# A change to a kernel

A Trainium2 kernel in raw Bass. Each change is traced through the code before it is run; then its result is given, and at the end why.

## The inputs

From the reference program:

~~~python
D_MODEL = 1024
BATCH = 1
SEQ = 256
DEPTH = 1
DEC_BATCH = 1
DEC_SEQ = 64
PAST_LEN = 256
CHUNK = 64
EPS = 1e-6
MLSTM_HEADS = 4
MLSTM_HEAD_DIM = D_MODEL // MLSTM_HEADS
MLSTM_WIDTH = MLSTM_HEADS * MLSTM_HEAD_DIM
CONV_W = 4
GMLP_GROUPS = 4
GMLP_WIDTH = D_MODEL
GMLP_GROUP_DIM = GMLP_WIDTH // GMLP_GROUPS
GMLP_CHUNK = 128
N_MEM = 256
MEM_HEADS = 4
MEM_HEAD_DIM = D_MODEL // MEM_HEADS
MEM_WIDTH = MEM_HEADS * MEM_HEAD_DIM
N_BRANCH = 3
N_GROUPS = 4
EXPERTS_PER_GROUP = 8
N_EXPERTS = N_GROUPS * EXPERTS_PER_GROUP
TOP_K = 2
D_EXPERT = 256
IN_COLS = 4 * MLSTM_WIDTH + 2 * MLSTM_HEADS + 2 * GMLP_WIDTH + MEM_WIDTH + N_BRANCH * D_MODEL
kernel_name = "hybrid_mlstm_gmlp_memattn_hmoe_step"
~~~

The reference program's inputs, by name, type and shape:

~~~text
x_prompt: float32 [1, 256, 1024]
x_sample: float32 [1, 64, 1024]
mem_prompt: float32 [1, 256, 1024]
cache_mem_k: float32 [1, 1, 256, 4, 256]
cache_mem_v: float32 [1, 1, 256, 4, 256]
state_mlstm_C: float32 [1, 1, 4, 256, 256]
state_mlstm_n: float32 [1, 1, 4, 256]
state_mlstm_m: float32 [1, 1, 4]
state_mlstm_conv: float32 [1, 1, 3, 2048]
norm_mix_g: float32 [1, 1024]
w_in: float32 [1, 1024, 10248]
mlstm_i_b: float32 [1, 4]
mlstm_f_b: float32 [1, 4]
mlstm_conv_w: float32 [1, 4, 2048]
mlstm_conv_b: float32 [1, 2048]
mlstm_norm_g: float32 [1, 1024]
gmlp_norm_g: float32 [1, 1024]
gmlp_norm_b: float32 [1, 1024]
gmlp_w_s: float32 [1, 4, 128, 128]
gmlp_b_s: float32 [1, 4, 128]
mem_norm_g: float32 [1, 1024]
w_mem_k: float32 [1, 1024, 1024]
w_mem_v: float32 [1, 1024, 1024]
w_br_mlstm: float32 [1, 1024, 1024]
w_br_gmlp: float32 [1, 1024, 1024]
w_br_mem: float32 [1, 1024, 1024]
w_out: float32 [1, 1024, 1024]
norm_moe_g: float32 [1, 1024]
w_router_group: float32 [1, 1024, 4]
b_router_group: float32 [1, 4]
w_router_expert: float32 [1, 1024, 32]
b_router_expert: float32 [1, 32]
w_exp_gate: float32 [1, 32, 1024, 256]
w_exp_up: float32 [1, 32, 1024, 256]
w_exp_down: float32 [1, 32, 256, 1024]
norm_final_g: float32 [1024]
~~~

## The kernel

This version passes the check below. Parts that the changes do not touch are left out, as marked.

~~~python
import numpy as np
from contextlib import ExitStack
import concourse.bass as bass
from concourse import mybir
FP32 = mybir.dt.float32
FP32R = mybir.dt.float32r
I32 = mybir.dt.int32
U32 = mybir.dt.uint32
ALU = mybir.AluOpType
ACT = mybir.ActivationFunctionType
AX = mybir.AxisListType
D = 1024
KC = D // 128
TP, TS = 256, 64
T = TP + TS
TILES = [(0, 128), (128, 128), (256, 64)]
H, HD = 4, 256
CW = 4
NMEM = 256
G, EPG, DE = 4, 8, 256
E = G * EPG
GW = EPG + 2
EPS = 1e-6
QSCALE = HD ** -0.5
RING = 2
UW = 2048
# ... lines 27 to 30 left out
SLOTS = 128
LEVELS = -(-T // SLOTS)
NS = 7
STREAM = []
# ... lines 35 to 38 left out
STREAM += [(E - 1, "D")]
# ... lines 40 to 46 stand in the diff
def make_steps():
# ... lines 48 to 55 left out
        for half in range(2):
# ... lines 57 to 170 left out
_seen = {("pj", "A"): 0, ("pj", "D"): 0, ("ms", "A"): 0, ("ms", "D"): 0, ("hx", "A"): 0, ("hx", "D"): 0}
# ... lines 172 to 181 left out
def build_kernel(nc, ins, outs):
    I, O = ins, outs
    ctx = ExitStack()
    with ctx:
        def sb(name, shape, dt=FP32):
            return ctx.enter_context(nc.sbuf_tensor(name, shape, dt))
        def sem(name):
            return ctx.enter_context(nc.semaphore(name))
# ... lines 190 to 193 left out
        def rounded(name, off, *dims):
            return nc.alloc_sbuf_tensor_at(name, [128, *dims], FP32R, offset=ARENA_AT + 4 * off, align_bytes=32)
        def at(off, *dims):
            n = int(np.prod(dims))
            assert off + n <= ARENA, (off, n)
            v = arena[:, off:off + n]
            if len(dims) == 2:
                v = v.rearrange("p (a b) -> p a b", b=dims[1])
            elif len(dims) == 3:
                v = v.rearrange("p (a b c) -> p a b c", b=dims[1], c=dims[2])
            elif len(dims) == 4:
                v = v.rearrange("p (a b c d) -> p a b c d", b=dims[1], c=dims[2], d=dims[3])
            return v
# ... lines 207 to 209 left out
        x_tm = at(region(3 * D), 3, D)
# ... lines 211 to 213 left out
        xs_tm = at(XS, 3, D)
# ... lines 215 to 218 left out
        BR0 = region(2 * KC * T)
# ... lines 220 to 223 left out
        SP0 = region(2 * 2 * UW)
# ... lines 225 to 245 left out
        B0 = place[0]
# ... lines 247 to 270 left out
        assert off[0] <= ARENA and off[0] - B0 >= 0, off[0]
        MIX0 = B0 + 3 * H * (HD + 2) + KC * T + 3 * HD + 2 * 2 * TS + 2 * 2 * (HD + 2)
# ... lines 273 to 294 stand in the diff
        weights = take(3, G * GW)
        one = [take(3, E) for _ in range(2)]
# ... lines 297 to 311 left out
        ident = sb("ident", [128, 128])
        iota = sb("iota", [128, E])
        slotno = sb("slotno", [128, SLOTS])
        iog = sb("iog", [128, 3, G])
        before = sb("before", [128, 128])
        onesr = sb("onesr", [4, TP])
        ones128 = sb("ones128", [128, 128])
        prT = sb("prT", [128, P_ALL])
# ... lines 320 to 330 left out
        nf_g = ws2[:, :, :].rearrange("p a b -> p (a b)")
# ... lines 332 to 337 left out
        ssx = sb("ssx", [128, 24])
        var = sb("var", [128, 24])
        sd = sb("sd", [128, 24])
        rs = sb("rs", [128, 24])
        nt = sb("nt", [128, 24])
# ... lines 343 to 352 left out
        more = sb("more", [1, 1], I32)
# ... lines 354 to 359 stand in the diff
        BANKS = {"pj": pj, "ms": ms, "hx": ms}
# ... lines 361 to 365 left out
        s_ss = sem("squares_summed")
        s_var = sem("variance")
        s_sd = sem("deviation")
        s_xs = sem("x_scaled")
        ready = {"pj": sem("pj_ready"), "ms": sem("ms_ready"), "hx": sem("hx_ready")}
        freed = {(r, e): sem(f"{r}_evacuated_{e}") for r in ("pj", "ms", "hx") for e in "AD"}
# ... lines 372 to 388 left out
        s_mix, s_wsT = sem("gate_used"), sem("wsT_masked")
# ... lines 390 to 396 stand in the diff
        u_hi, u_lo = sem("dense_unit_high"), sem("dense_unit_rest")
# ... lines 398 to 403 left out
        m_hi, m_lo, m_used = sem("unit_high"), sem("unit_rest"), sem("unit_used")
# ... lines 405 to 418 stand in the diff
            s = _by_name[name]
            return freed[s["ring"], s["eng"]], s["evacuated"]
        def until(engine, semaphore, value):
            if not isinstance(value, int) or value > 0:
                engine.wait_ge(semaphore, value)
# ... lines 424 to 428 left out
        def _(sp):
            for r0, name in ((P_MIX, "norm_mix_g"), (P_MEM, "mem_norm_g")):
                sp.dma_start(prows[r0:r0 + 8, :], I[name][0, :].rearrange("(c p) -> c p", p=128)).then_inc(s_gains, 16)
            for i in range(2):
                sp.dma_start(mem_tm[:, i, :], I["mem_prompt"][0, i * 128:(i + 1) * 128, :]).then_inc(s_mem[i], 16)
                src = I["w_mem_k"][0, i * (D // 2):(i + 1) * (D // 2), 0:256].rearrange("(k p) n -> p k n", p=128)
                dst = ringw[:, 0, i * (UW // 2):(i + 1) * (UW // 2)].rearrange("p (k n) -> p k n", n=256)
                sp.dma_start(dst, src).then_inc(unit_full[0] if i else u0_full, 16)
            def load_unit(lv, u):
                x, part = STREAM[u]
                if isinstance(lv, int) and u < NS:
                    if u == 0:
                        sp.wait_ge(*done("br", 0, 7))
                    elif u == 1:
                        sp.wait_ge(*done("gate", 1, 7))
                    elif u == 2:
                        sp.wait_ge(*done("br", 1, 7))
                        sp.wait_ge(s_gvout, 16)
# ... lines 447 to 454 stand in the diff
                    elif u == 6:
                        sp.wait_ge(s_logits, 1)
# ... lines 457 to 460 left out
                dst = raw_w[u % NS]
# ... lines 462 to 464 left out
                else:
                    k0 = 0 if part == "A" else 4
# ... lines 467 to 487 left out
            need = sp.value_load(more[0:1, 0:1], min_val=0, max_val=LEVELS - 1)
            with sp.If(need >= 1):
                with sp.Fori(1, LEVELS) as lv:
# ... lines 491 to 504 stand in the diff
            def project(s, out_rows, out_cols, pairs):
                for k, (l, r) in enumerate(pairs):
# ... lines 507 to 519 left out
            for s in STEPS:
# ... lines 521 to 712 left out
                elif kind == "sp":
# ... lines 714 to 717 left out
                    for i, (t0, n) in enumerate(TILES):
# ... lines 719 to 728 stand in the diff
                    mm(b[:, 0:3 * G], before[:, :], ohc, start=True, stop=False)
                    mm(b[:, G:3 * G], ones128[:, :], ohc[:, 0:2 * G], start=False, stop=False)
                    last = mm(b[:, 2 * G:3 * G], ones128[:, :], ohc[:, 0:G], start=False, stop=True)
                elif kind == "totals":
                    for i in range(3):
                        last = mm(b[:, 0:G], ones128[:, :], ohg[:, i, :], start=i == 0, stop=i == 2)
                last.then_inc(ready[s["ring"]], 1)
# ... lines 736 to 742 stand in the diff
                    pe.wait_ge(m_onehot, G * lv + g + 1)
                    b = pj[:, 0, :] if g else ms[:, 3, :]
                    for i in range(3):
                        last = mm(b[:, 2 * g:2 * g + 2], og[:, i, g, :], tokid[:, i, :], start=i == 0, stop=i == 2)
                    if g in (0, G - 1):
# ... lines 748 to 758 stand in the diff
                for half in range(2):
# ... lines 760 to 762 left out
            def slot_weights(lv):
                pe.wait_ge(s_pone, 1)
                until(pe, m_htl, E * lv)
                for g in range(G):
                    for part in range(2):
                        for i in range(3):
                            cs = slice(g * GW, (g + 1) * GW)
# ... lines 770 to 781 stand in the diff
                if part == "A":
# ... lines 783 to 798 stand in the diff
                              start=k0 + j == 0, stop=k0 == 4 and j == 11)
                last.then_inc(m_used, 1)
# ... lines 801 to 808 left out
            def down(lv, x):
                u, e = AT[x, "D"], x % EPG
                pe.wait_ge(m_lo, NU * lv + u + 1)
                if x < E - 1:
                    pe.wait_ge(m_htl, E * lv + x + 1)
# ... lines 814 to 820 stand in the diff
                        order = [(c, 0, wp) for c in range(2) for wp in range(2)] + [(c, 1, 0) for c in range(2)]
                    for j, (c, xp, wp) in enumerate(order):
                        if x == E - 1 and half == 0 and j == 4:
                            pe.wait_ge(m_htl, E * lv + x + 1)
                        last = mm(pj[:, 2 + half, :], hidT[:, x % 2, xp, c, :], w_r[u % NS][:, wp, c * D + half * 512:c * D + half * 512 + 512],
                                  start=e == 0 and j == 0, stop=e == EPG - 1 and j == 5)
# ... lines 827 to 849 stand in the diff
                    keep_busy(9)
                slot_rows_T(lv, 0)
                for x in range(E):
                    g, e = x // EPG, x % EPG
                    gate_up(lv, x, "A")
                    if x == 0:
                        slot_weights(lv)
                    if x:
                        hidden_T(lv, x - 1)
# ... lines 859 to 874 stand in the diff
            level(0)
            need = pe.value_load(more[0:1, 0:1], min_val=0, max_val=LEVELS - 1)
# ... lines 877 to 881 left out
        def _(act):
# ... lines 883 to 888 left out
            for r0, name in ((P_MOE, "norm_moe_g"), (P_HN, "mlstm_norm_g")):
                act.dma_start(prows[r0:r0 + 8, :], I[name][0, :].rearrange("(c p) -> c p", p=128)).then_inc(s_par2, 16)
# ... lines 891 to 896 stand in the diff
# ... lines 897 to 901 left out
            def first_unit_high(half, signal):
                cs = slice(half * (UW // 2), half * (UW // 2) + UW // 2)
# ... lines 904 to 917 left out
            for s in STEPS:
# ... lines 919 to 1070 left out
                elif kind == "sp":
# ... lines 1072 to 1077 left out
                    af(u_r[:, 0, c, :], uT[:, c, :], ACT.Copy).then_inc(s_uh, 1)
                elif kind == "br" and a[0] == 1:
                    c = a[1]
# ... lines 1081 to 1087 stand in the diff
                elif kind == "u":
# ... lines 1089 to 1094 left out
                elif kind == "res":
# ... lines 1096 to 1105 left out
                    act.wait_ge(*done("res", u, i))
                    act.wait_ge(s_ss, 5 + k)
# ... lines 1108 to 1114 stand in the diff
                elif kind == "lgt":
# ... lines 1116 to 1122 left out
                    unit_first_part(s["unit"] + RING)
# ... lines 1124 to 1133 stand in the diff
                if x == 0:
                    act.wait_ge(m_combined, lv + 1)
                af(sgh[:, x % 2, :], pj[:, x % 2, 0:DE], ACT.Silu, scale=comb[:, x // EPG, EPG:EPG + 1]).then_inc(m_silu, 1)
            def hidden_high(lv, x):
                act.wait_ge(m_ht, E * lv + x + 1)
# ... lines 1139 to 1155 stand in the diff
                for x in range(1, E + 1):
                    g, e = x // EPG, x % EPG
                    silu_gate(lv, x - 1)
                    if x == E:
# ... lines 1160 to 1171 stand in the diff
                    if x + 1 < E:
# ... lines 1173 to 1199 stand in the diff
        @block.vector
        def _(dve):
# ... lines 1202 to 1207 left out
            def refine(k, c0, c1, signal=None):
# ... lines 1209 to 1214 left out
                if signal is None:
# ... lines 1216 to 1234 stand in the diff
            v.memset(onesr[:, :], 1.0)
# ... lines 1236 to 1240 left out
            def slot_index(lv, k):
                dve.wait_ge(m_slot, 2 * lv + k + 1)
                if k == 0:
# ... lines 1244 to 1255 stand in the diff
            def rest(dst, x, high, count, value, signal):
                dve.wait_ge(count, value)
                v.tensor_tensor(dst, x, high, ALU.subtract).then_inc(signal, 1)
# ... lines 1259 to 1261 left out
            def conv(c):
# ... lines 1263 to 1265 left out
                for j in range(CW - 1):
                    ins = v.scalar_tensor_tensor(o, r[:, j:j + CONVW], prT[:, P_CW + 16 * j + c:P_CW + 16 * j + c + 1], o, ALU.mult, ALU.add)
# ... lines 1268 to 1273 left out
            for s in STEPS:
# ... lines 1275 to 1504 left out
                elif kind == "res":
                    u, i = a
                    n = TILES[i][1]
                    x_ = x_tm[0:n, i, u * 256:u * 256 + 256]
# ... lines 1509 to 1526 stand in the diff
                    v.tensor_scalar(var[:, 20:23], ssx[:, 20:23], 1.0 / D, EPS, ALU.mult, ALU.add).then_inc(s_var, 1)
# ... lines 1528 to 1535 left out
                elif kind == "lgt":
                    dve.wait_ge(s_logits, 1)
                    for i, (t0, n) in enumerate(TILES):
                        ins = v.scalar_tensor_tensor(lg[0:n, i, :], ms[0:n, 3, i * 64:i * 64 + G + E], rs[0:n, 20 + i:21 + i], wrb[0:n, :], ALU.mult, ALU.add)
# ... lines 1540 to 1547 left out
                elif kind == "ranks":
# ... lines 1549 to 1556 left out
                    for i in range(3):
                        ins = v.tensor_tensor(masked[:, i, :, :], lg[:, i, G:].rearrange("p (g e) -> p g e", e=EPG), ohg[:, i, :].unsqueeze(2).to_broadcast([128, G, EPG]), ALU.mult)
# ... lines 1559 to 1561 left out
                        ins = v.max(emax[:, i, :], elog[:, i, :])
# ... lines 1563 to 1568 stand in the diff
                    link(v.tensor_scalar(cnt[:, 1:2], cnt[:, 0:1], SLOTS + 0.5, None, ALU.is_ge))
# ... lines 1570 to 1603 left out
            def hidden(lv, x):
                dve.wait_ge(m_silu, E * lv + x + 1)
                until(dve, m_ht, E * lv + x - 1)
                v.scalar_tensor_tensor(hid[:, x % 2, :], pj[:, x % 2, DE:2 * DE], comb[:, x // EPG, x % EPG:x % EPG + 1], sgh[:, x % 2, :], ALU.mult, ALU.mult).then_inc(m_hid, 1)
            def hidden_rest(lv, x):
# ... lines 1609 to 1626 stand in the diff
                    unit_rest(lv, u)
                dve.wait_ge(m_comb, lv + 1)
                v.tensor_copy(comb[:, :, :].rearrange("p g e -> p (g e)"), ms[:, 0, 0:G * GW]).then_inc(m_combined, 1)
                dve.wait_ge(m_combined, lv + 1)
                for x in range(1, E + 1):
# ... lines 1632 to 1638 stand in the diff
                        slot_x_rest(lv, ROWS_AT[x - 1])
                    hidden_rest(lv, x - 1)
                    if x + 1 < E:
# ... lines 1642 to 1679 stand in the diff
        @block.gpsimd
        def _(pool):
# ... lines 1682 to 1689 left out
            g.affine_select(out=ident[:, :], in_=ident[:, :], compare_op=ALU.not_equal, fill=1.0, base=0, pattern=[[-1, 128]], channel_multiplier=1).then_inc(s_const, 1)
            g.memset(ones128[:, :], 1.0)
            g.iota(iota[:, :], pattern=[[1, E]], base=0, channel_multiplier=0, allow_small_or_imprecise_dtypes=True)
# ... lines 1693 to 1699 stand in the diff
            g.affine_select(out=sel[0:H, :, :], in_=sel[0:H, :, :], compare_op=ALU.not_equal, fill=1.0, base=0, pattern=[[-1, H], [0, 128]], channel_multiplier=1).then_inc(s_const, 1)
# ... lines 1701 to 1727 left out
            for s in STEPS:
# ... lines 1729 to 1773 left out
                elif kind == "c1" and a[2] == 1:
                    h, seq, _ = a
# ... lines 1776 to 1786 left out
                elif kind == "nT":
                    pool.wait_ge(*done("nT"))
                    for k, name in enumerate(("mlstm_n_prompt", "mlstm_n_sample")):
                        pool.dma_start(O[name][0, 0].rearrange("h (k p) -> (h k) p", p=128), nrow[2 * H * k:2 * H * k + 2 * H, :]).then_inc(s_nout, 16)
# ... lines 1791 to 1821 stand in the diff
            pool.wait_ge(s_c1out, 16 * H)
# ... lines 1823 to 1825 left out
INS = ["x_prompt", "x_sample", "mem_prompt", "cache_mem_k", "cache_mem_v", "state_mlstm_C", "state_mlstm_n", "state_mlstm_m", "state_mlstm_conv",
# ... lines 1827 to 1833 stand in the diff
def kernel(**inputs):
# ... lines 1835 to 1837 left out
    arrays, ins, outs = {}, {}, {}
    for name in INS:
        a = np.ascontiguousarray(inputs[name])
        arrays["in_" + name] = a
        ins[name] = nc.dram_tensor("in_" + name, a.shape, mybir.dt.from_np(a.dtype), kind="ExternalInput").ap()
    for name, shape in OUTS:
# ... lines 1844 to 1847 stand in the diff
~~~

## The check

Each version is built for the chip and then run in the instruction-level simulator with its race detector on. The run must end, and the outputs must be finite and agree with the reference within bounds. A version can fail by a data race, a semaphore race, a deadlock, NaN or inf, wrong values, a read of memory that it has not written, or a refusal by the build. The simulator fills memory that was never written with NaN and refuses most reads of bytes that still belong to an earlier tile.

## Change 1, to the kernel above

~~~diff
--- before.py
+++ after.py
@@ -40,7 +40,7 @@
 NU = len(STREAM)
 AT = {what: u for u, what in enumerate(STREAM)}
 ROWS_AT = {5: 1, 9: 2, 17: 3}
-OUTS_OF = [(0, 1, 2, 3, 4, 5)] * (G - 1) + [(0, 2, 4, 1, 3, 5)]
+NO_ROW = 512
 QK0, V0, O0, I0, F0, U0, GV0, MQ0, GATE0 = 0, 2048, 3072, 4096, 4100, 4104, 5128, 6152, 7176
 RES_ORDER = ((0, 1, 2), (0, 1, 2), (0, 1, 2), (2, 0, 1))
 P_MIX, P_MEM, P_MOE, P_HN, P_CW, P_CB, P_ALL = 0, 8, 16, 24, 32, 96, 112
@@ -273,22 +273,18 @@
         pair_v = rounded("pair_v", MIX0, KC, 2, TS)
         pair_gv = rounded("pair_gv", Q0 + 3 * D, KC, 2, TS)
         pair_mix = rounded("pair_mix", MIX0, KC, 2, TS)
-        gm_g = at(BR0 + 2 * UW, D)
-        y_tm = at(B0, 3, D)
         hnT = at(B0 + 2 * KC * T, KC, T)
         SLOT_AT = (BR0, XN0, Q0, Q0 + 2 * UW, SP0 + 2 * UW, RING0, B0 + 2 * UW)
         w_r = [rounded(f"w_r{k}", o, 2, UW) for k, o in enumerate(SLOT_AT)]
         raw_w = [at(o + UW, UW) for o in SLOT_AT]
-        yo = rounded("yo", SP0, 2, D)
-        ohT = rounded("ohT", SP0 + 2 * D, G, 3 * 128)
         hid = at(SP0 + 2 * D + G * 384, 2, DE)
         hidT = rounded("hidT", XN0 + 2 * UW, 2, 2, 2, 128)
         sgh = at(Q0 + 4 * UW, 2, DE)
         assert Q0 + 4 * UW + 2 * DE <= B0
         xrow = at(XS, 3, D)
+        squares = x_tm[:, 0, 0:512]
         xg = [rounded(f"xg{k}", B0 + k * 2 * KC * SLOTS, KC, 2, SLOTS) for k in range(2)]
         og = rounded("og", B0 + 2 * KC * G * SLOTS, 3, G, SLOTS)
-        og_f = at(B0 + 2 * KC * G * SLOTS, 3, G, SLOTS)
         off[0] = B0 + 2 * KC * G * SLOTS + 3 * G * SLOTS
         pone_r = rounded("pone_r", off[0], 2, 3, G * GW)
         take(2, 3, G * GW)
@@ -354,6 +350,8 @@
         tokf = sb("tokf", [128, 3, 2])
         tokid = sb("tokid", [128, 3, 2], FP32R)
         slot_token = sb("slot_token", [128, G], U32)
+        slot_out = sb("slot_out", [128, G], U32)
+        gpk = sb("gpk", [128, KC])
         x_rows = nc.dram_tensor("x_rows", (T, D), FP32, kind="Internal").ap()
         pj = ctx.enter_context(nc.psum_tensor("pj", [128, 4, 512], FP32))
         ms = ctx.enter_context(nc.psum_tensor("ms", [128, 4, 512], FP32))
@@ -390,7 +388,7 @@
         s_bs, s_spm = sem("spatial_bias_loaded"), sem("u_gated")
         s_gelu, s_pair, s_top = sem("gv_sample_gelu"), sem("sample_parts_paired"), sem("sample_high_copied")
         s_gng, s_gnd, s_gvout = sem("gn_loaded"), sem("gv_normed"), sem("gv_out")
-        s_nfg, s_gm = sem("nf_g_loaded"), sem("moe_g_loaded")
+        s_nfg, s_gpk = sem("nf_g_loaded"), sem("moe_gain_loaded")
         s_lgx, s_lge, s_route, s_pone = sem("router_arg"), sem("router_exp"), sem("routed"), sem("expert_weights_split")
         s_tokid, s_rows = sem("token_numbers"), sem("x_rows_written")
         s_logits, s_lgT, s_more = sem("logits_summed"), sem("logits_scaled"), sem("levels_counted")
@@ -405,14 +403,14 @@
         m_onehot, m_slot, m_index = sem("token_onehots"), sem("slot_tokens_summed"), sem("slot_tokens_copied")
         m_row, m_rowT, m_xgh, m_xgl = [sem(f"slot_rows_loaded{k}") for k in range(G)], sem("slot_rows_T"), sem("slot_x_high"), sem("slot_x_rest")
         m_comb, m_combined = sem("slot_weights_summed"), sem("slot_weights_copied")
-        m_tr, m_ohT = sem("onehots_transposed"), sem("onehots_T_copied")
+        m_outrow = sem("slot_output_rows_ready")
         m_silu, m_hid = sem("moe_silu"), sem("moe_hidden")
         m_ht, m_hth, m_htl = sem("moe_hT"), sem("moe_hT_high"), sem("moe_hT_rest")
-        m_yh, m_yl = sem("moe_y_high"), sem("moe_y_rest")
-        m_scatter, m_add = sem("scattered"), sem("residual_added")
+        m_yadd = sem("group_residual_added")
         t_key = sem("level_keys")
-        m_yhalf, s_yg, s_fin1, s_frd = sem("first_half_summed"), sem("y_times_gain"), sem("y_final_by_act"), sem("final_scale_ready")
-        s_frs, s_fin, s_yout = sem("final_scale"), sem("y_final"), sem("y_out")
+        m_yhalf, m_gss, m_gvar, m_gsd = sem("first_half_summed"), sem("group_squares_summed"), sem("group_variance"), sem("group_deviation")
+        m_grs, m_yfin, m_ygain = sem("group_scale"), sem("group_rows_final"), sem("group_times_gain")
+        m_yout = [sem(f"group_rows_out{k}") for k in range(G)]
         block = ctx.enter_context(nc.Block())
         NPJ, NMS = len(_ring_steps["pj"]), len(_ring_steps["ms"])
         def done(*name):
@@ -447,8 +445,8 @@
                     elif u == 4:
                         for j, i in enumerate(RES_ORDER[3]):
                             t0, n = TILES[i]
-                            sp.wait_ge(s_xs, 3 + 9 + j + 1)
-                            sp.dma_start(x_rows[t0:t0 + n, :], xs_tm[0:n, i, :]).then_inc(s_rows, 16)
+                            sp.wait_ge(*done("res", 3, i))
+                            sp.dma_start(x_rows[t0:t0 + n, :], x_tm[0:n, i, :]).then_inc(s_rows, 16)
                         sp.wait_ge(ready["pj"], NPJ)
                     elif u == 5:
                         sp.wait_ge(u_lo, len(UNITS))
@@ -491,14 +489,6 @@
                     with sp.If(need >= lv):
                         for u in range(NU):
                             load_unit(lv, u)
-            for i, (t0, n) in enumerate(TILES):
-                if i == 1:
-                    sp.wait_ge(s_fin, need + 1)
-                else:
-                    sp.wait_ge(s_fin1, need * 2 + (i // 2 + 1))
-                dst = O["y_prompt"][0, t0:t0 + n, :] if i < 2 else O["y_sample"][0]
-                sp.dma_start(dst, y_tm[0:n, i, :]).then_inc(s_yout, 16)
-            sp.wait_ge(s_yout, 48)
         @block.tensor
         def _(pe):
             mm, tr = nc.tensor.matmul, nc.tensor.transpose
@@ -719,10 +709,10 @@
                         last = mm(b[:, t0:t0 + n], gv_tm[:, i, c * 128:c * 128 + 128], wsT[:, g, 0:n], start=True, stop=True)
                 elif kind == "hnT":
                     c, = a
-                    for j, i in enumerate(RES_ORDER[c // 2]):
+                    for i in RES_ORDER[c // 2]:
                         t0, n = TILES[i]
-                        pe.wait_ge(s_xs, 3 + 3 * (c // 2) + j + 1)
-                        last = tr(b[:, t0:t0 + n], xs_tm[0:n, i, c * 128:(c + 1) * 128], ident[0:n, 0:n])
+                        pe.wait_ge(*done("res", c // 2, i))
+                        last = tr(b[:, t0:t0 + n], x_tm[0:n, i, c * 128:(c + 1) * 128], ident[0:n, 0:n])
                 elif kind == "ranks":
                     pe.wait_ge(s_route, 1)
                     ohc = ohg.rearrange("p i g -> p (i g)")
@@ -736,7 +726,7 @@
                 if kind == "totals":
                     keep_busy(2)
             def slot_tokens(lv):
-                until(pe, m_add, 6 * G * lv)
+                until(pe, m_xgl, 2 * G * lv)
                 if isinstance(lv, int):
                     pe.wait_ge(s_tokid, 1)
                 for g in range(G):
@@ -748,11 +738,12 @@
                         last.then_inc(m_slot, 1)
             def slot_rows_T(lv, g):
                 if g == 0:
-                    until(pe, m_yl, 2 * G * lv)
-                elif g == 1:
-                    pe.wait_ge(m_ohT, G * lv + G)
-                elif g == 3:
-                    pe.wait_ge(m_add, 6 * G * lv + 6)
+                    until(pe, m_yadd, 2 * G * lv)
+                else:
+                    pe.wait_ge(m_xgl, 2 * (G * lv + g))
+                if g == 1:
+                    for e in "AD":
+                        pe.wait_ge(freed["hx", e], _seen["hx", e])
                 pe.wait_ge(m_row[g], 16 * lv + 16)
                 banks = pj if g == 0 else ms
                 cols_of = xrow[:, g % 3, :].rearrange("s (p k) -> s k p", k=KC)
@@ -770,12 +761,6 @@
                             last = mm(ms[:, 0, cs], og[:, i, g, :], pone_r[:, part, i, cs],
                                       start=g + part + i == 0, stop=part + i == 3, skip_group_check=True)
                 last.then_inc(m_comb, 1)
-            def onehots_T(lv, g):
-                if g >= 2:
-                    pe.wait_ge(m_ohT, G * lv + g - 1)
-                for i in range(3):
-                    last = tr(ms[:, 2 + g % 2, i * 128:(i + 1) * 128], og_f[:, i, g, :], ident[:, :])
-                last.then_inc(m_tr, 1)
             def gate_up(lv, x, part):
                 u, g = AT[x, part], x // EPG
                 k0 = 0
@@ -783,16 +768,17 @@
                     until(pe, m_hid, E * lv + x - 1)
                 else:
                     k0 = 4
-                if x % EPG == 0:
-                    pe.wait_ge(m_xgh, 2 * (G * lv + g) + (1 if part == "A" else 2))
                 if x == 0 and part == "A":
                     pe.wait_ge(m_index, 2 * lv + 2)
+                    pe.wait_ge(m_outrow, 2 * lv + 2)
                 pe.wait_ge(m_lo, NU * lv + u + 1)
                 w = w_r[u % NS].rearrange("p a (h k n) -> p a k h n", h=2, n=DE)
                 order = [(k, xp, wp) for k in range(4) for xp, wp in PARTS]
                 if x % EPG == 0:
                     order = [(k, 0, wp) for k in range(4) for wp in range(2)] + [(k, 1, 0) for k in range(4)]
                 for j, (k, xp, wp) in enumerate(order):
+                    if x % EPG == 0 and j < 8 and wp == 0:
+                        pe.wait_ge(m_xgh, KC * (G * lv + g) + k0 + k + 1)
                     if x % EPG == 0 and j == 8:
                         pe.wait_ge(m_xgl, 2 * (G * lv + g) + (1 if part == "A" else 2))
                     last = mm(pj[:, x % 2, :].rearrange("p (h n) -> p h n", h=2), xg[g % 2][:, k0 + k, xp, :], w[:, wp, k, :, :],
@@ -814,7 +800,7 @@
                 else:
                     pe.wait_ge(m_hth, E * lv + x + 1)
                 if e == 0:
-                    until(pe, m_yl, 2 * (G * lv + x // EPG))
+                    until(pe, m_yadd, 2 * (G * lv + x // EPG))
                 for half in range(2):
                     order = [(c, xp, wp) for c in range(2) for xp, wp in PARTS]
                     if x == E - 1:
@@ -827,23 +813,6 @@
                     if half == 0 and e == EPG - 1:
                         last.then_inc(m_yhalf, 1)
                 last.then_inc(m_used, 1)
-            def scatter(lv, g, k):
-                o = OUTS_OF[g][k]
-                i, half = o // 2, o % 2
-                gg = G * lv + g
-                if k == 0:
-                    pe.wait_ge(m_ohT, G * (lv + 1))
-                    until(pe, m_add, 6 * gg)
-                    if g < 2:
-                        pe.wait_ge(m_xgl, 2 * (G * lv + g + 2) + 2)
-                elif k >= 2:
-                    pe.wait_ge(m_add, 6 * gg + k - 1)
-                fresh = k == 0 or half != OUTS_OF[g][k - 1] % 2
-                for part in range(2):
-                    if fresh:
-                        pe.wait_ge(m_yl if part else m_yh, 2 * gg + half + 1)
-                    last = mm(ms[:, 2 + k % 2, :], ohT[:, g, i * 128:(i + 1) * 128], yo[:, part, half * 512:half * 512 + 512], start=part == 0, stop=part == 1)
-                last.then_inc(m_scatter, 1)
             def level(lv):
                 slot_tokens(lv)
                 if isinstance(lv, int):
@@ -859,16 +828,10 @@
                     gate_up(lv, x, "B")
                     if x:
                         down(lv, x - 1)
-                    if 1 <= x <= G:
-                        onehots_T(lv, x - 1)
                     if x in ROWS_AT:
                         slot_rows_T(lv, ROWS_AT[x])
-                    if g and e >= 2:
-                        scatter(lv, g - 1, e - 2)
                 hidden_T(lv, E - 1)
                 down(lv, E - 1)
-                for o in range(6):
-                    scatter(lv, G - 1, o)
             pe.wait_ge(*done("res", 3, 2))
             pe.wait_ge(s_lgT, 1)
             pe.wait_ge(*done("ranks"))
@@ -891,6 +854,7 @@
             act.dma_start(prows[P_CW:P_CW + 64, :], I["mlstm_conv_w"][0].rearrange("j (c p) -> (j c) p", p=128)).then_inc(s_par2, 16)
             act.dma_start(prows[P_CB:P_CB + 16, :], I["mlstm_conv_b"][0, :].rearrange("(c p) -> c p", p=128)).then_inc(s_par2, 16)
             act.dma_start(srows[0:48, :], I["state_mlstm_conv"][0, 0].rearrange("j (c p) -> (j c) p", p=128)).then_inc(s_srows, 16)
+            act.dma_start(gpk[:, :], I["norm_moe_g"][0, :].rearrange("(p k) -> p k", k=KC)).then_inc(s_gpk, 16)
             act.dma_start(srows[48:56, :], I["state_mlstm_n"][0, 0].rearrange("h (c p) -> (h c) p", p=128)).then_inc(s_srows, 16)
             act.wait_ge(s_init, 1)
             af(sd[:, 23:24], var[:, 23:24], ACT.Sqrt)
@@ -1081,7 +1045,6 @@
                     if c == 0:
                         act.wait_ge(*done("br", 0, 7))
                         act.wait_ge(*done("sp", 7))
-                        act.dma_start(gm_g, I["norm_moe_g"][0, :].partition_broadcast(128)).then_inc(s_gm, 16)
                         act.dma_start(nf_g, I["norm_final_g"].partition_broadcast(128)).then_inc(s_nfg, 16)
                     act.wait_ge(s_mix, 16 + c + 1)
                     af(mix_r[:, 0, c, :], mixT[:, c, :], ACT.Copy).then_inc(s_mixh, 1)
@@ -1108,7 +1071,7 @@
                     af(junk[0:n, :], x_tm[0:n, i, u * 256:(u + 1) * 256], ACT.Square, accum_out=sq[0:n, i, u:u + 1]).then_inc(s_ss, 1)
                 elif kind == "hnT" and a[0] % 2 == 0:
                     c, = a
-                    af(hnT[:, c, :], b[:, 0:T], ACT.Copy).then_inc(free, 1)
+                    af(hnT[:, c, :], b[:, 0:T], ACT.Copy, scale=prT[:, P_MOE + c:P_MOE + c + 1]).then_inc(free, 1)
                 elif kind == "moe_var":
                     act.wait_ge(s_var, 5)
                     af(sd[:, 20:23], var[:, 20:23], ACT.Sqrt).then_inc(s_sd, 1)
@@ -1124,10 +1087,14 @@
             def slot_x_high(lv, g):
                 if g >= 2:
                     act.wait_ge(m_used, NU * lv + AT[EPG * (g - 1) - 1, "B"] + 1)
+                if g == 0 and isinstance(lv, int):
+                    act.wait_ge(s_gpk, 16)
                 banks = pj if g == 0 else ms
                 for half in range(2):
                     act.wait_ge(m_rowT, 2 * (G * lv + g) + half + 1)
-                    af(xg[g % 2][:, 4 * half:4 * half + 4, 0, :], banks[:, 2 + half, :].rearrange("p (k s) -> p k s", s=SLOTS), ACT.Copy).then_inc(m_xgh, 1)
+                    for j in range(4):
+                        k = 4 * half + j
+                        af(xg[g % 2][:, k, 0, :], banks[:, 2 + half, j * SLOTS:(j + 1) * SLOTS], ACT.Copy, scale=gpk[:, k:k + 1]).then_inc(m_xgh, 1)
             def silu_gate(lv, x):
                 act.wait_ge(m_used, NU * lv + AT[x, "B"] + 1)
                 until(act, m_hid, E * lv + x - 1)
@@ -1139,17 +1106,15 @@
                 if x >= 2:
                     act.wait_ge(m_used, NU * lv + AT[x - 2, "D"] + 1)
                 af(hidT[:, x % 2, 0, :, :].rearrange("p a b -> p (a b)"), ms[:, x % 2, 0:DE], ACT.Copy).then_inc(m_hth, 1)
-            def onehots_T(lv, g):
-                act.wait_ge(m_tr, G * lv + g + 1)
-                af(ohT[:, g, :], ms[:, 2 + g % 2, 0:384], ACT.Copy).then_inc(m_ohT, 1)
-            def y_high(lv, g):
-                until(act, m_scatter, 6 * (G * lv + g))
+            def group_squares(lv, g):
+                if isinstance(lv, int):
+                    act.wait_ge(s_rows, 48)
                 for half in range(2):
-                    if half == 0:
-                        act.wait_ge(m_yhalf, G * lv + g + 1)
-                    else:
-                        act.wait_ge(m_used, NU * lv + AT[EPG * g + EPG - 1, "D"] + 1)
-                    af(yo[:, 0, half * 512:half * 512 + 512], pj[:, 2 + half, :], ACT.Copy).then_inc(m_yh, 1)
+                    act.wait_ge(m_yadd, 2 * (G * lv + g) + half + 1)
+                    af(squares, xrow[:, g % 3, half * 512:half * 512 + 512], ACT.Square, scale=D ** -0.5, accum_out=ssx[:, 2 * g + half:2 * g + half + 1]).then_inc(m_gss, 1)
+            def group_deviation(lv, g):
+                act.wait_ge(m_gvar, G * lv + g + 1)
+                af(sd[:, g:g + 1], var[:, g:g + 1], ACT.Sqrt).then_inc(m_gsd, 1)
             def level(lv):
                 slot_x_high(lv, 0)
                 unit_high(lv, 4)
@@ -1160,12 +1125,12 @@
                         if isinstance(lv, int):
                             act.wait_ge(s_sd, 5)
                         af(sd[:, 23:24], var[:, 23:24], ACT.Sqrt)
-                    if g and e == 1:
-                        y_high(lv, g - 1)
                     if x + 1 < E:
                         unit_high(lv, AT[x + 1, "A"])
-                    if 2 <= x <= G + 1:
-                        onehots_T(lv, x - 2)
+                    if g and e == 2:
+                        group_squares(lv, g - 1)
+                    elif g and e == 4:
+                        group_deviation(lv, g - 1)
                     if x - 1 in ROWS_AT:
                         slot_x_high(lv, ROWS_AT[x - 1])
                     hidden_high(lv, x - 1)
@@ -1173,27 +1138,17 @@
                         unit_high(lv, AT[x + 1, "B"])
                     if x < E:
                         unit_high(lv, AT[x, "D"])
-                y_high(lv, G - 1)
-                for k, o in enumerate(OUTS_OF[G - 1][0:5]):
-                    i, half = o // 2, o % 2
-                    n, cs = TILES[i][1], slice(half * 512, half * 512 + 512)
-                    act.wait_ge(m_add, 6 * G * lv + (6 * (G - 1) + k + 1))
-                    af(xrow[0:n, i, cs], x_tm[0:n, i, cs], ACT.Square, scale=D ** -0.5, accum_out=ssx[0:n, 2 * i + half:2 * i + half + 1]).then_inc(s_ss, 1)
-                act.wait_ge(s_var, lv + 6)
-                af(sd[:, 0:3], var[:, 0:3], ACT.Sqrt).then_inc(s_sd, 1)
-                act.wait_ge(s_frs, 5 * lv + 5)
-                for j, i in enumerate((0, 2)):
-                    n = TILES[i][1]
-                    act.wait_ge(s_yg, 4 * lv + 2 * j + 2)
-                    af(y_tm[0:n, i, :], y_tm[0:n, i, :], ACT.Copy, scale=rs[0:n, i:i + 1]).then_inc(s_fin1, 1)
+                group_squares(lv, G - 1)
+                group_deviation(lv, G - 1)
+                act.wait_ge(m_grs, 5 * (G * lv + G))
+                act.wait_ge(m_ygain, 2 * lv + 1)
+                y_ = xrow[:, (G - 1) % 3, 0:512]
+                af(y_, y_, ACT.Copy, scale=rs[:, G - 1:G]).then_inc(m_yfin, 1)
             level(0)
             need = act.value_load(more[0:1, 0:1], min_val=0, max_val=LEVELS - 1)
             with act.If(need >= 1):
                 with act.Fori(1, LEVELS) as lv:
                     with act.If(need >= lv):
-                        act.wait_ge(m_scatter, 6 * G * lv)
-                        act.wait_ge(s_fin, lv)
-                        act.wait_ge(s_fin1, 2 * lv)
                         for u in range(4):
                             unit_high(lv, u)
                         level(lv)
@@ -1216,19 +1171,23 @@
                     link(last)
                 else:
                     last.then_inc(signal, 1)
-            def final_refine(lv, k):
-                r, q, d = rs[:, 0:3], nt[:, 0:3], var[:, 0:3]
-                dve.wait_ge(s_sd, k)
-                v.reciprocal(r, sd[:, 0:3]).then_inc(s_frs, 1)
-                dve.wait_ge(s_frs, 5 * lv + 1)
-                v.tensor_tensor(q, r, r, ALU.mult).then_inc(s_frs, 1)
-                dve.wait_ge(s_frs, 5 * lv + 2)
-                v.tensor_tensor(q, q, d, ALU.mult).then_inc(s_frs, 1)
-                dve.wait_ge(s_frs, 5 * lv + 3)
-                v.tensor_scalar(q, q, -0.5, 1.5, ALU.mult, ALU.add).then_inc(s_frs, 1)
-                dve.wait_ge(s_frs, 5 * lv + 4)
-                v.tensor_tensor(r, r, q, ALU.mult).then_inc(s_frs, 1)
-                dve.wait_ge(s_frs, 5 * lv + 5)
+            def group_variance(lv, g):
+                dve.wait_ge(m_gss, 2 * (G * lv + g) + 2)
+                v.tensor_scalar(var[:, g:g + 1], ssx[:, 2 * g:2 * g + 1], ssx[:, 2 * g + 1:2 * g + 2], EPS, ALU.add, ALU.add).then_inc(m_gvar, 1)
+            def group_scale(lv, g):
+                r, q, d = rs[:, g:g + 1], nt[:, g:g + 1], var[:, g:g + 1]
+                n = 5 * (G * lv + g)
+                dve.wait_ge(m_gsd, G * lv + g + 1)
+                v.reciprocal(r, sd[:, g:g + 1]).then_inc(m_grs, 1)
+                dve.wait_ge(m_grs, n + 1)
+                v.tensor_tensor(q, r, r, ALU.mult).then_inc(m_grs, 1)
+                dve.wait_ge(m_grs, n + 2)
+                v.tensor_tensor(q, q, d, ALU.mult).then_inc(m_grs, 1)
+                dve.wait_ge(m_grs, n + 3)
+                v.tensor_scalar(q, q, -0.5, 1.5, ALU.mult, ALU.add).then_inc(m_grs, 1)
+                dve.wait_ge(m_grs, n + 4)
+                v.tensor_tensor(r, r, q, ALU.mult).then_inc(m_grs, 1)
+                dve.wait_ge(m_grs, n + 5)
             v.memset(var[:, :], 1.0)
             v.memset(sq[:, :, :], 1.0)
             v.memset(ssx[:, :], 1.0).then_inc(s_init, 1)
@@ -1244,12 +1203,20 @@
                     v.tensor_copy(slot_token[:, 0:1], ms[:, 3, 0:1]).then_inc(m_index, 1)
                 else:
                     v.tensor_copy(slot_token[:, 1:G], pj[:, 0, 0:2 * G].rearrange("p (g a) -> p g a", a=2)[:, 1:G, 0]).then_inc(m_index, 1)
+            def output_rows():
+                v.tensor_scalar(slot_out[:, 0:1], ms[:, 3, 1:2], float(NO_ROW), None, ALU.add).then_inc(m_outrow, 1)
+                v.tensor_scalar(slot_out[:, 1:G], pj[:, 0, 0:2 * G].rearrange("p (g a) -> p g a", a=2)[:, 1:G, 1], float(NO_ROW), None, ALU.add).then_inc(m_outrow, 1)
             def slot_x_rest(lv, g):
+                if g == 0 and isinstance(lv, int):
+                    dve.wait_ge(s_gpk, 16)
                 banks = pj if g == 0 else ms
                 for half in range(2):
-                    dve.wait_ge(m_xgh, 2 * (G * lv + g) + half + 1)
-                    x_ = xg[g % 2][:, 4 * half:4 * half + 4, :, :]
-                    v.tensor_tensor(x_[:, :, 1, :], banks[:, 2 + half, :].rearrange("p (k s) -> p k s", s=SLOTS), x_[:, :, 0, :], ALU.subtract).then_inc(m_xgl, 1)
+                    for j in range(4):
+                        k = 4 * half + j
+                        dve.wait_ge(m_xgh, KC * (G * lv + g) + k + 1)
+                        ins = v.scalar_tensor_tensor(xg[g % 2][:, k, 1, :], banks[:, 2 + half, j * SLOTS:(j + 1) * SLOTS], gpk[:, k:k + 1], xg[g % 2][:, k, 0, :],
+                                                     ALU.mult, ALU.subtract)
+                    ins.then_inc(m_xgl, 1)
             def unit_second_part(n):
                 dve.wait_ge(u_hi, n + 1)
                 v.tensor_tensor(unit_r[n % RING][:, 1, :], ringw[:, n % RING, :], unit_r[n % RING][:, 0, :], ALU.subtract).then_inc(u_lo, 1)
@@ -1509,18 +1476,13 @@
                     if i == 2:
                         link(v.tensor_tensor(x_, x_, b[TS:2 * TS, 0:256], ALU.add))
                     v.tensor_tensor(x_, x_, b[0:n, 0:256], ALU.add).then_inc(free, 1)
-                    if (u, i) == (0, 0):
-                        dve.wait_ge(s_gm, 16)
-                    dve.wait_ge(*done("res", u, i))
-                    cs = slice(u * 256, u * 256 + 256)
-                    v.tensor_tensor(xs_tm[0:n, i, cs], x_tm[0:n, i, cs], gm_g[0:n, cs], ALU.mult).then_inc(s_xs, 1)
                     if (u, i) == (0, 1):
                         unit_rest(0, 0)
                     elif (u, s["place"]) == (1, 2):
                         unit_rest(0, 1)
                 elif kind == "hnT" and a[0] % 2:
                     c, = a
-                    v.tensor_copy(hnT[:, c, :], b[:, 0:T]).then_inc(free, 1)
+                    v.tensor_scalar(hnT[:, c, :], b[:, 0:T], prT[:, P_MOE + c:P_MOE + c + 1], None, ALU.mult).then_inc(free, 1)
                 elif kind == "moe_var":
                     dve.wait_ge(s_ss, 5 + 12)
                     link(v.tensor_reduce(ssx[:, 20:23], sq[:, :, :], axis=AX.X, op=ALU.add))
@@ -1563,6 +1525,7 @@
                     link(ins)
                     v.tensor_tensor(expo[:, :, G:G + 1], emax[:, :, 1:2], emax[:, :, 0:1], ALU.subtract).then_inc(s_lgx, 1)
                     slot_index(0, 1)
+                    output_rows()
                 elif kind == "totals":
                     link(v.tensor_reduce(cnt[:, 0:1], b[0:1, 0:G], axis=AX.X, op=ALU.max))
                     v.tensor_copy(cnt[:, 3:4], cnt[:, 0:1]).then_inc(free, 1)
@@ -1609,18 +1572,13 @@
                 dve.wait_ge(m_hth, E * lv + x + 1)
                 v.tensor_tensor(hidT[:, x % 2, 1, :, :].rearrange("p a b -> p (a b)"), ms[:, x % 2, 0:DE], hidT[:, x % 2, 0, :, :].rearrange("p a b -> p (a b)"),
                                 ALU.subtract).then_inc(m_htl, 1)
-            def y_rest(lv, g, halves=(0, 1)):
-                for half in halves:
-                    dve.wait_ge(m_yh, 2 * (G * lv + g) + half + 1)
-                    cols_ = slice(half * 512, half * 512 + 512)
-                    v.tensor_tensor(yo[:, 1, cols_], pj[:, 2 + half, :], yo[:, 0, cols_], ALU.subtract).then_inc(m_yl, 1)
-            def add_result(lv, g, k):
-                o = OUTS_OF[g][k]
-                i, half = o // 2, o % 2
-                n = TILES[i][1]
-                dve.wait_ge(m_scatter, 6 * (G * lv + g) + k + 1)
-                x_ = x_tm[0:n, i, half * 512:half * 512 + 512]
-                v.tensor_tensor(x_, x_, ms[0:n, 2 + k % 2, :], ALU.add).then_inc(m_add, 1)
+            def y_add(lv, g, half):
+                if half == 0:
+                    dve.wait_ge(m_yhalf, G * lv + g + 1)
+                else:
+                    dve.wait_ge(m_used, NU * lv + AT[EPG * g + EPG - 1, "D"] + 1)
+                x_ = xrow[:, g % 3, half * 512:half * 512 + 512]
+                v.tensor_tensor(x_, x_, pj[:, 2 + half, :], ALU.add).then_inc(m_yadd, 1)
             def level(lv):
                 slot_x_rest(lv, 0)
                 for u in range(2, 5):
@@ -1632,7 +1590,16 @@
                     g, e = x // EPG, x % EPG
                     hidden(lv, x - 1)
                     if g and e == 1:
-                        y_rest(lv, g - 1)
+                        y_add(lv, g - 1, 0)
+                        y_add(lv, g - 1, 1)
+                    elif g and e == 3:
+                        group_variance(lv, g - 1)
+                    elif g and e == 5:
+                        group_scale(lv, g - 1)
+                        if g == 1 and isinstance(lv, int):
+                            dve.wait_ge(s_nfg, 16)
+                        y_ = xrow[:, (g - 1) % 3, :]
+                        v.scalar_tensor_tensor(y_, y_, rs[:, g - 1:g], nf_g[:, :], ALU.mult, ALU.mult).then_inc(m_yfin, 1)
                     if x + 1 < E:
                         unit_rest(lv, AT[x + 1, "A"])
                     if x - 1 in ROWS_AT:
@@ -1642,38 +1609,31 @@
                         unit_rest(lv, AT[x + 1, "B"])
                     if x < E:
                         unit_rest(lv, AT[x, "D"])
-                    if g and g < G and e >= 3:
-                        add_result(lv, g - 1, e - 3)
-                    elif g >= 2 and e == 0:
-                        add_result(lv, g - 2, 5)
-                y_rest(lv, G - 1, (0,))
-                add_result(lv, G - 1, 0)
-                y_rest(lv, G - 1, (1,))
-                for k in range(1, 6):
-                    add_result(lv, G - 1, k)
-                dve.wait_ge(m_add, 6 * G * (lv + 1))
-                x_ = x_tm[0:TS, 2, 512:D]
-                v.scalar_tensor_tensor(sgh[0:TS, :, :].rearrange("p a b -> p (a b)"), x_, 1.0 / D, x_, ALU.mult, ALU.mult, accum_out=ssx[0:TS, 5:6]).then_inc(s_ss, 1)
-                dve.wait_ge(s_ss, 6 * lv + 23)
-                for i in range(3):
-                    ins = v.tensor_scalar(var[:, i:i + 1], ssx[:, 2 * i:2 * i + 1], ssx[:, 2 * i + 1:2 * i + 2], EPS, ALU.add, ALU.add)
-                ins.then_inc(s_var, 1)
-                final_refine(lv, lv + 6)
-                if isinstance(lv, int):
-                    dve.wait_ge(s_nfg, 16)
-                v.scalar_tensor_tensor(y_tm[:, 1, :], x_tm[:, 1, :], rs[:, 1:2], nf_g[:, :], ALU.mult, ALU.mult).then_inc(s_fin, 1)
+                y_add(lv, G - 1, 0)
+                y_add(lv, G - 1, 1)
+                y_ = xrow[:, (G - 1) % 3, :]
+                for half in range(2):
+                    cs = slice(half * 512, half * 512 + 512)
+                    dve.wait_ge(m_gss, 2 * (G * lv + G - 1) + half + 1)
+                    v.tensor_tensor(y_[:, cs], y_[:, cs], nf_g[:, cs], ALU.mult).then_inc(m_ygain, 1)
+                group_variance(lv, G - 1)
+                group_scale(lv, G - 1)
+                dve.wait_ge(m_ygain, 2 * lv + 2)
+                v.tensor_scalar(y_[:, 512:D], y_[:, 512:D], rs[:, G - 1:G], None, ALU.mult).then_inc(m_yfin, 1)
             level(0)
             dve.wait_ge(s_more, 1)
             need = dve.value_load(more[0:1, 0:1], min_val=0, max_val=LEVELS - 1)
             with dve.If(need >= 1):
                 with dve.Fori(1, LEVELS) as lv:
                     with dve.If(need >= lv):
-                        dve.wait_ge(m_scatter, 6 * G * lv)
+                        for k in range(G):
+                            dve.wait_ge(m_yout[k], 16 * lv)
                         v.tensor_scalar(key, key, -float(SLOTS), None, ALU.add).then_inc(t_key, 1)
                         dve.wait_ge(t_key, lv)
                         token_onehots(0, G)
                         slot_index(lv, 0)
                         slot_index(lv, 1)
+                        output_rows()
                         for u in range(2):
                             unit_rest(lv, u)
                         level(lv)
@@ -1693,7 +1653,7 @@
             g.iota(slotno[:, :], pattern=[[1, SLOTS]], base=1, channel_multiplier=0, allow_small_or_imprecise_dtypes=True)
             link(g.iota(iog[:, :, :], pattern=[[0, 3], [-1, G]], base=2 * G, channel_multiplier=0, allow_small_or_imprecise_dtypes=True))
             link(g.memset(iog[64:128, 2, :], -1.0))
-            g.iota(tokf[:, :, :], pattern=[[128, 3], [0, 2]], base=0, channel_multiplier=1, allow_small_or_imprecise_dtypes=True)
+            g.iota(tokf[:, :, :], pattern=[[128, 3], [-NO_ROW, 2]], base=0, channel_multiplier=1, allow_small_or_imprecise_dtypes=True)
             link(g.memset(before[:, :], 1.0))
             g.affine_select(out=before[:, :], in_=before[:, :], compare_op=ALU.is_gt, fill=0.0, base=0, pattern=[[1, 128]], channel_multiplier=-1)
             link(g.memset(sel[0:H, :, :], 0.0))
@@ -1791,31 +1751,34 @@
                 elif kind == "u" and a[0] == 7:
                     pool.wait_ge(s_gnd, 3)
                     pool.dma_start(O["gmlp_v_sample"][0, 0], gv_tm[0:64, 2, :]).then_inc(s_gvout, 16)
-            def gather_rows(lv):
+            def gather_rows(lv, k):
+                if k < 2:
+                    pool.wait_ge(m_index, 2 * lv + k + 1)
+                elif k == 3:
+                    pool.wait_ge(m_yout[0], 16 * lv + 16)
+                pool.indirect_dma_start(xrow[:, k % 3, :], None, x_rows, bass.IndirectOffsetOnAxis(slot_token[:, k:k + 1], 0)).then_inc(m_row[k], 16)
+            def rows_out(lv, k):
+                pool.wait_ge(m_yfin, (G + 1) * lv + k + (2 if k == G - 1 else 1))
+                pool.indirect_dma_start(O["y_rows"], bass.IndirectOffsetOnAxis(slot_out[:, k:k + 1], 0), xrow[:, k % 3, :], None,
+                                        bounds_check=T - 1, oob_is_err=False).then_inc(m_yout[k], 16)
+            def level(lv):
+                for k in range(3):
+                    gather_rows(lv, k)
+                pool.wait_ge(m_outrow, 2 * lv + 2)
+                rows_out(lv, 0)
+                gather_rows(lv, 3)
+                for k in range(1, G):
+                    rows_out(lv, k)
                 for k in range(G):
-                    if k < 2:
-                        pool.wait_ge(m_index, 2 * lv + k + 1)
-                    elif k == 3:
-                        pool.wait_ge(m_rowT, 2 * G * lv + 2)
-                    pool.indirect_dma_start(xrow[:, k % 3, :], None, x_rows, bass.IndirectOffsetOnAxis(slot_token[:, k:k + 1], 0)).then_inc(m_row[k], 16)
-            def times_gain(lv):
-                for j, k in enumerate((0, 3, 2, 5)):
-                    o = OUTS_OF[G - 1][k]
-                    i, half = o // 2, o % 2
-                    n, cs = TILES[i][1], slice(half * 512, half * 512 + 512)
-                    pool.wait_ge(m_add, 6 * G * lv + 6 * (G - 1) + k + 1)
-                    g.tensor_tensor(y_tm[0:n, i, cs], x_tm[0:n, i, cs], nf_g[0:n, cs], ALU.mult).then_inc(s_yg, 1)
+                    pool.wait_ge(m_yout[k], 16 * lv + 16)
             pool.wait_ge(s_rows, 48)
             pool.wait_ge(ready["pj"], NPJ)
-            gather_rows(0)
-            pool.wait_ge(s_nfg, 16)
-            times_gain(0)
+            level(0)
             pool.wait_ge(s_more, 1)
             need = pool.value_load(more[0:1, 0:1], min_val=0, max_val=LEVELS - 1)
             for lv in range(1, LEVELS):
                 with pool.If(need >= lv):
-                    gather_rows(lv)
-                    times_gain(lv)
+                    level(lv)
             pool.wait_ge(s_mout, 32)
             pool.wait_ge(s_memout, 64)
             pool.wait_ge(s_cvout, 32)
@@ -1827,7 +1790,7 @@
        "norm_mix_g", "w_in", "mlstm_i_b", "mlstm_f_b", "mlstm_conv_w", "mlstm_conv_b", "mlstm_norm_g", "gmlp_norm_g", "gmlp_norm_b",
        "gmlp_w_s", "gmlp_b_s", "mem_norm_g", "w_mem_k", "w_mem_v", "w_br_mlstm", "w_br_gmlp", "w_br_mem", "w_out", "norm_moe_g",
        "w_router_group", "b_router_group", "w_router_expert", "b_router_expert", "w_exp_gate", "w_exp_up", "w_exp_down", "norm_final_g"]
-OUTS = [("y_prompt", (1, TP, D)), ("y_sample", (1, TS, D)), ("mem_k_prompt", (1, 1, NMEM, H, HD)), ("mem_v_prompt", (1, 1, NMEM, H, HD)),
+OUTS = [("y_rows", (T, D)), ("mem_k_prompt", (1, 1, NMEM, H, HD)), ("mem_v_prompt", (1, 1, NMEM, H, HD)),
         ("mlstm_C_prompt", (1, 1, H, HD, HD)), ("mlstm_n_prompt", (1, 1, H, HD)), ("mlstm_m_prompt", (1, 1, H)), ("mlstm_conv_prompt", (1, 1, CW - 1, 2 * D)),
         ("mlstm_C_sample", (1, 1, H, HD, HD)), ("mlstm_n_sample", (1, 1, H, HD)), ("mlstm_m_sample", (1, 1, H)), ("mlstm_conv_sample", (1, 1, CW - 1, 2 * D)),
         ("gmlp_v_sample", (1, 1, TS, D))]
@@ -1844,4 +1807,5 @@
         outs[name] = nc.dram_tensor("out_" + name, shape, FP32, kind="ExternalOutput").ap()
     build_kernel(nc, ins, outs)
     r = run_bass_kernel_spmd(nc, [arrays], core_ids=[0])
-    return tuple(r.results[0]["out_" + name] for name, _ in OUTS)
+    y = r.results[0]["out_y_rows"]
+    return (y[0:TP].reshape(1, TP, D), y[TP:T].reshape(1, TS, D)) + tuple(r.results[0]["out_" + name] for name, _ in OUTS[1:])
~~~

### Trace

1. Hunks in order.
- Constants: `OUTS_OF` goes, `NO_ROW = 512` comes.
- Views: `gm_g`, `y_tm`, `yo`, `ohT`, `og_f` go; `squares = x_tm[:, 0, 0:512]` comes.
- Tensors: `slot_out` [128,4] U32 and `gpk` [128,8].
- Semaphores: 13 names go and 13 come, counting `m_yout` as four.
- SP: `x_rows` is written from `x_tm`; the final y DMAs go.
- PE: `hnT` transposes `x_tm`; new waits in `slot_tokens`, `slot_rows_T`, `gate_up` and `down`; `onehots_T` and `scatter` go.
- ACT: `gpk` load, scaled `hnT`, eight copies in `slot_x_high`, `group_squares`, `group_deviation`, one scaling at the end.
- DVE: `output_rows`, eight-part `slot_x_rest`, `y_add`, `group_variance`, `group_scale`.
- Pool: `tokf` pattern, `rows_out`, new `level`.
- Host: `y_rows` is split in two.

2. Are the output indices right? `tokf` now holds token in column 0 and token − 512 in column 1. A filled slot sums to token − 512, and `float(NO_ROW)` added gives token; an empty slot gives 512. `bounds_check=T - 1` is 319 with `oob_is_err=False`, so empty slots write nothing. Empty slots gather row 0, which is finite.

3. Who reads the index banks before they are reused? `output_rows` reads `ms[:, 3]` and `pj[:, 0]` after `slot_index(0, 1)` has waited for `m_slot` 2. `gate_up` for x = 0 writes `pj[:, 0]` behind `pe.wait_ge(m_outrow, 2 * lv + 2)`, and `slot_rows_T(1)`, which writes `ms` bank 3, follows at x = 5. Pool waits on the same value before `rows_out(0)`. `keep_busy`'s bank is left out.

4. Is the gain layout right? For `hnT`, chunk c partition p is dimension c·128+p, and `prT[:, P_MOE + c]` comes from rows loaded as `(c p)`. For slots, `"s (p k) -> s k p"` puts dimension 8p+k on partition p, and `gpk` is loaded as `"(p k) -> p k"`. Both agree. ACT and DVE each wait for `s_gpk` 16. The lines that fill `prT` are left out.

5. `x_tm` readers: PE and SP wait for `done("res", u, i)`, the DVE evacuation of the last addition. At u = 3 the earlier u are behind it on DVE. `squares` overwrites tile 0 only after `act.wait_ge(s_rows, 48)`, and the PE transposes precede the `m_yadd` that ACT also needs.

6. Can the pipeline lock? Group 0: PE's `down(7)` at x = 8; DVE `y_add` at x = 9; ACT squares at x = 10; DVE variance at 11; ACT sqrt at 12; DVE scale and `m_yfin` 1 at 13. Pool then sends row set 0, waits `m_yout[0]` 16, and gathers set 3 into `xrow[:, 0]`, needed by PE at x = 17. Groups 1 and 2 reach `m_yfin` 2 and 3. At the end ACT and DVE add one each, and `rows_out(3)` waits 3 + 2 = 5. No cycle. ACT's increment follows `m_grs` 20, which DVE issues after group 2's `m_yfin`, so the wait for 3 is not met early.

7. In-place chain on `xrow`: `y_add` to Square by `m_yadd`; Square to the DVE rewrite by `m_gss`; `rs` by the closing `m_grs` wait. In the last group DVE multiplies half h after `m_gss` 7 + h, and ACT scales half 0 after `m_ygain` 1. Each pair has its wait.

8. Do the two Squares of one group collide? Both write `squares`, the same 128 × 512 floats: `af(squares, xrow[:, g % 3, half * 512:...], ACT.Square, ...).then_inc(m_gss, 1)`. Before half 1 the only wait is `m_yadd` 2g + 2, from DVE's second `y_add`. That `y_add` waits for `m_used`, not `m_gss`. For group 0, both `m_yadd` counts come from DVE's x = 9, so half 1 issues right after half 0. Nothing observes half 0's completion.

9. Do other lines close it? From group to group, yes: `group_deviation` waits `m_gvar`, whose producer waits `m_gss` 2g + 2. Within a group, none. The Trainium skill's ScalarE page says back-to-back ACTIVATEs overlap by about 93 ns, and the VectorE page shows that issue order there is no data fence. FIFO is stated for the queue; the Trainium skill does not say that overlapping writes of two ACTIVATEs need no wait. The kernel treats such rewrites as needing one: the earlier Square into `junk` waits `act.wait_ge(s_ss, 5 + k)`, its own previous count, and `link(g.iota(iog...))` precedes a memset of part of `iog`. The removed final Squares wrote distinct slices of `xrow`. This rewrite has no such wait, so it is an unordered write against write.

10. PSUM sharing in `slot_x_high`. ACT now reads bank 2 in four pieces and raises `m_xgh` after each; DVE waits for `KC * (G * lv + g) + k + 1` and reads piece k from that bank while ACT reads piece k + 1. The removed code handed over a whole bank. The Trainium skill's PSUM page says ScalarE-read with VectorE-read on one bank and quadrant raises the collision. The addresses are read-only, so the detector may pass it, but it is a second ordering fault.

11. `y_rows` scatters: `rows_out(1)` to `(3)` are mutually unordered, though `m_yout[0]` is waited for before them. Real rows are disjoint, since each token has one group. A detector that takes the whole tensor as written would object; one using indices would not.

12. Slot reuse: `slot_rows_T` waits `m_xgl` 2(4·lv + g) before rewriting `ms` banks 2 and 3; `down` at group start waits `m_yadd` before `pj` banks 2 and 3. `wait_ge(freed["hx", e], _seen["hx", e])` is met by steps already run. These hold.

13. Weighing: values, indices and progress hold. The first fault is likely the pair of Squares into `squares` with no `m_gss` wait between; the shared-bank reads come earlier in time but touch no written bytes. The remaining doubt is whether in-order writes of one engine are accepted. Forecast: a data race.

Verdict before the run: it fails with a data race (chance of passing: 40 in 100).

### Result

The version failed with a data race.

~~~text
PsumBankConflict: PSUM bank conflict (core 0): DVE READ(pj) and the earlier Activation READ(pj) both use PSUM bank 2, partitions 0-31, and nothing orders them: the earlier instruction is Activation instruction #383 and engine DVE is only synchronized with Activation instructions through #380.
Prior Instruction I-9725 : ACT Activation out=[dt.float32r@xg0_68_set+768:[[2048, 128], [1, 128]]] in=[dt.float32@pj_set+1408:[[2048, 128], [1, 128]], 0, dt.float32@gpk_set+3:[[8, 128], [1, 1]], 0] func=ActivationFunctionType.Copy  update:S[slot_x_high]++1
Current Instruction I-12132 : DVE TensorScalarPtr wait:S[slot_x_high]>=1 out=[dt.float32r@xg0_68_set+128:[[2048, 128], [1, 128]]] in=[dt.float32@pj_set+1024:[[2048, 128], [1, 128]], dt.float32@gpk_set:[[8, 128], [1, 1]], dt.float32r@xg0_68_set:[[2048, 128], [1, 128]]] op0=AluOpType.mult reverse0=False op1=AluOpType.subtract reverse1=False apply_transpose=False is_tensor_scalar_addr=False is_scalar_tensor_tensor=True is_tensor_tensor_scan=False negate_second_output=False 
~~~

## Trying a fix

Step 10 found this: DVE #I-12132 reads `pj` bank 2 at offset 1024 after `slot_x_high` 1, while ACT #383, I-9725, reads piece 3 at 1408. DVE is synchronized only through #380. A repair can hand over four pieces. Steps 8 and 9's unordered `squares` rewrite is mended too.

~~~diff
--- before.py
+++ after.py
@@ -1112,4 +1112,5 @@
                 for half in range(2):
                     act.wait_ge(m_yadd, 2 * (G * lv + g) + half + 1)
+                    until(act, m_gss, 2 * (G * lv + g) + half)
                     af(squares, xrow[:, g % 3, half * 512:half * 512 + 512], ACT.Square, scale=D ** -0.5, accum_out=ssx[:, 2 * g + half:2 * g + half + 1]).then_inc(m_gss, 1)
             def group_deviation(lv, g):
@@ -1212,7 +1213,7 @@
                 banks = pj if g == 0 else ms
                 for half in range(2):
+                    dve.wait_ge(m_xgh, KC * (G * lv + g) + 4 * half + 4)
                     for j in range(4):
                         k = 4 * half + j
-                        dve.wait_ge(m_xgh, KC * (G * lv + g) + k + 1)
                         ins = v.scalar_tensor_tensor(xg[g % 2][:, k, 1, :], banks[:, 2 + half, j * SLOTS:(j + 1) * SLOTS], gpk[:, k:k + 1], xg[g % 2][:, k, 0, :],
                                                      ALU.mult, ALU.subtract)
~~~

Waiting for 4 or 8 counts puts every ACT read of a bank before DVE's first read of it, for all groups. ACT needs nothing from `m_xgl` there, so no cycle arises. The `m_gss` wait counts only earlier Squares. No total changes. What remains is what the first message hid: the mutually unordered `y_rows` scatters, or a left-out bank user near `output_rows`. That leaves a pass somewhat more likely than not. Chance of passing: 66 in 100.

The patched version passed the check.

The pass confirms that handing over each bank after its fourth piece clears the conflict; it was not run on a chip. The patch cures the fault. For that it gives up the overlap of DVE's first pieces with ACT's last reads in the same bank, and its other hunk orders each Square after the one before it. PE's count per piece stays. The `m_gss` hunk was not tested alone, so its need is unproven. The `y_rows` scatters that the forecast feared passed unchanged.

## Why change 1 failed

The deciding rule is in the message and on the PSUM page of the Trainium skill alike: two engines may not use one bank and quadrant at once, even when both read.

Before the change one ACT copy read the whole bank, and DVE's wait `2 * (G * lv + g) + half + 1` followed that copy.

A chip would be harmed where the reads overlap: the page measured ScalarE-read with VectorE-read raising the error, with mostly wrong data.

The trace in hindsight. The outcome was reached with the wrong fault ranked first. Step 10 had the true cause but discounted it.

Step 10, "read-only, so the detector may pass it": the detector refuses read against read by two engines in one bank and quadrant when nothing orders them.

Step 13, "The first fault is likely the pair of Squares": the bank conflict is what was reported.

Steps 8 and 9 name a second possible fault, both Squares writing `squares` with no `m_gss` wait between. No run shows whether the checker objects, because the patched version adds that wait together with the other one.

The pass settles step 11's doubt for the simulator: the `y_rows` scatters are accepted.

Steps 3, 4 and 12 leaned on left-out lines (`keep_busy`, the filling of `prT`, `freed["hx", e]`).

To carry over. When one PSUM evacuation is split into pieces with a semaphore count per piece, check that each access of the other engine is ordered against every piece that uses the same bank and quadrant, not only against its own piece, even if both engines only read. Waiting for the last piece in the bank, as the patch does, is one way.
